# A change to a kernel

A Trainium2 kernel in raw Bass. Each change is traced through the code before it is run; then its result is given, and at the end why.

## The inputs

From the reference program:

~~~python
D_MODEL = 1024
BATCH = 1
SEQ = 256
DEPTH = 1
D_MIX = D_MODEL
HGRN_WIDTH = (3 * D_MIX) // 4
HGRN_DK = 128
HGRN_HEADS = HGRN_WIDTH // HGRN_DK
HGRN_DV = HGRN_WIDTH // HGRN_HEADS
HGRN_CHUNK = 64
ATTN_WIDTH = D_MIX - HGRN_WIDTH
ATTN_HEAD_DIM = 64
ATTN_HEADS = ATTN_WIDTH // ATTN_HEAD_DIM
ROT_DIM = ATTN_HEAD_DIM // 4
ROPE_THETA = 500000.0
MOBA_BLOCK = 256
MOBA_TOPK = 3
Q_BLOCK = 128
N_EXPERTS = 32
TOP_K = 4
D_FF = D_MODEL
SWIGLU_ALPHA = 1.702
SWIGLU_LIMIT = 7.0
MOE_BLOCK = 256
N_MOD = 6
RMS_EPS = 1e-6
D_PROJ = 4 * HGRN_WIDTH + 3 * ATTN_WIDTH
kernel_name = "hymba_hgrn2_moba_moe_block"
_drawn_inputs = setup_inputs
def setup_inputs(seed: int = 0) -> dict:
    key = jax.random.key(seed)
    ks = jax.random.split(key, 20)
    f32 = jnp.float32
    nrm = lambda k, shape, s: jax.random.normal(k, shape, f32) * s
    x = jax.random.normal(ks[0], (BATCH, SEQ, D_MODEL), f32)
    c = jax.random.normal(ks[1], (BATCH, D_MODEL), f32)
    offset = jax.random.randint(ks[2], (BATCH, 1), 0, 4096, dtype=jnp.int32)
    positions = offset + jnp.arange(SEQ, dtype=jnp.int32)[None, :]
    return {
        "x": x,
        "c": c,
        "positions": positions,
        "w_ada": nrm(ks[3], (DEPTH, D_MODEL, N_MOD * D_MODEL), 0.5 * D_MODEL ** -0.5),
        "b_ada": nrm(ks[4], (DEPTH, N_MOD * D_MODEL), 0.02),
        "norm1_g": 1.0 + nrm(ks[5], (DEPTH, D_MODEL), 0.02),
        "w_in": nrm(ks[6], (DEPTH, D_MODEL, D_PROJ), D_MODEL ** -0.5),
        "hgrn_lb_logits": nrm(ks[7], (DEPTH + 1, HGRN_WIDTH), 0.5),
        "hgrn_norm_g": 1.0 + nrm(ks[8], (DEPTH, HGRN_DV), 0.02),
        "attn_norm_g": 1.0 + nrm(ks[9], (DEPTH, ATTN_HEAD_DIM), 0.02),
        "w_out": nrm(ks[10], (DEPTH, D_MIX, D_MODEL), D_MIX ** -0.5),
        "norm2_g": 1.0 + nrm(ks[11], (DEPTH, D_MODEL), 0.02),
        "w_router": nrm(ks[12], (DEPTH, D_MODEL, N_EXPERTS), D_MODEL ** -0.5),
        "b_router": nrm(ks[13], (DEPTH, N_EXPERTS), 0.01),
        "w_gate_up": nrm(ks[14], (DEPTH, N_EXPERTS, D_MODEL, 2 * D_FF), D_MODEL ** -0.5),
        "b_gate_up": nrm(ks[15], (DEPTH, N_EXPERTS, 2 * D_FF), 0.02),
        "w_down": nrm(ks[16], (DEPTH, N_EXPERTS, D_FF, D_MODEL), D_FF ** -0.5),
        "b_down": nrm(ks[17], (DEPTH, N_EXPERTS, D_MODEL), 0.02),
        "final_norm_g": 1.0 + nrm(ks[18], (D_MODEL,), 0.02),
    }
def setup_inputs(seed=0):
    import zlib
    import numpy as np
    out = dict(_drawn_inputs(seed))
    spreads = {}
    factors = {'norm1_g': 5.565,
     'hgrn_lb_logits': 3.691,
     'hgrn_norm_g': 7.068,
     'attn_norm_g': 40.224,
     'norm2_g': 16.255,
     'b_router': 29.782,
     'b_gate_up': 30.618,
     'b_down': 64.0,
     'final_norm_g': 8.311}
    for name, (base, spread) in spreads.items():
        noise = np.random.default_rng([zlib.crc32(name.encode()), seed]).standard_normal(out[name].shape)
        drawn = base * np.exp(spread * noise) if base else spread * noise
        out[name] = __import__('jax').numpy.asarray(drawn.astype(out[name].dtype))
    for name, factor in factors.items():
        out[name] = (out[name] * factor).astype(out[name].dtype)
    return out
~~~

## The kernel

This version passes the check below. Parts that the changes do not touch are left out, as marked.

~~~python
import math
from contextlib import ExitStack
import numpy as np
import concourse.bass as bass
from concourse import mybir
F32 = mybir.dt.float32
F32R = mybir.dt.float32r
I32 = mybir.dt.int32
U32 = mybir.dt.uint32
U8 = mybir.dt.uint8
ALU = mybir.AluOpType
ACT = mybir.ActivationFunctionType
AX = mybir.AxisListType
P = 128
D = 1024
T = 256
TT = T // P
KC = D // P
HEADS = 6
HW_ = HEADS * P
AH = 4
HD = 64
AW = AH * HD
ROT = HD // 4
HALF = ROT // 2
THETA = 500000.0
NE = 32
TOPK = 4
FF = D
CAP = 64
PASSES = T // CAP
EPS = 1e-6
ALPHA = 1.702
LIMIT = 7.0
U = 2048
SLOTS = 12
PRE = 4
GU_UNITS = 4
NU = 12
F32_UNIT = 10
SPLIT = [u for u in range(NU) if u != F32_UNIT]
BUFS = 3
BUF = {u: u % BUFS for u in SPLIT}
SG = {"a": slice(0, 4), "b": slice(2, 4)}
AT = {"a": slice(0, 4), "b": slice(4, 6)}
WIN_UNITS = 15
CG = 256
NEG = -1e30
MOD_BANKS = (6, 7, 0, 1, 2)
ROWS = 3 * KC + 2 * HEADS
def stream_plan():
    plan = [("ada1", k) for k in range(KC)]
    for j in range(WIN_UNITS):
        plan += [("win", j), ("ada2", j)]
    plan.append(("ada2", WIN_UNITS))
    plan += [("wout", j) for j in range(D // CG)]
    return plan
def decoder_block(nc, x, c, positions, w_ada, b_ada, norm1_g, w_in, lb_logits, hgrn_g, attn_g,
# ... lines 59 to 65 left out
    with ExitStack() as ctx:
        def sb(name, shape, dt=F32):
            return ctx.enter_context(nc.sbuf_tensor(name, shape, dt))
        def sem(name):
            return ctx.enter_context(nc.semaphore(name))
        ps = ctx.enter_context(nc.psum_tensor("ps", [P, 8 * 512], F32))
        def bank(b, n=1):
            return ps[:, b * 512:(b + n) * 512]
        ring = sb("ring", [P, SLOTS * U])
        whi = sb("whi", [P, BUFS, U], F32R)
        with nc.sbuf_tensor("ht", [P, KC, T], F32) as ht:
            pass
        wlo = sb("wlo", [P, BUFS, U], F32R)
        xg = sb("xg", [P, KC, 2, CAP], F32R)
        at = sb("at", [P, 6, 2, CAP], F32R)
        xs = sb("xs", [P, TT, D])
        hb = sb("hb", [P, TT, D])
        mod = sb("mod", [P, 4, D])
        yacc = sb("yacc", [P, TT, D])
        def slot(s):
            return ring[:, s * U:(s + 1) * U]
        arena_at = [PRE * U]
        def arena(n):
            a = arena_at[0]
            arena_at[0] += n
            assert arena_at[0] <= SLOTS * U
            return ring[:, a:a + n]
# ... lines 93 to 117 left out
        guT = sb("guT", [P, 8, CAP])
        sgz = sb("sgz", [P, 4, 2, CAP])
        pe_ = sb("pe_", [P, TT, CAP])
        gts = sb("gts", [P, T])
        bgu = sb("bgu", [P, NE, 16])
        posx = sb("posx", [P, TT, PASSES * NE + 1])
# ... lines 124 to 126 left out
        ident = sb("ident", [P, P])
# ... lines 128 to 130 left out
        iota_s = sb("iota_s", [P, TT, CAP])
# ... lines 132 to 134 left out
        count_i = sb("count_i", [P, 1], I32)
        sg = sgz[:, :, 0, :]
# ... lines 137 to 144 left out
        sums = small[:, 24:36]
# ... lines 146 to 161 left out
        outs = mod[:, 2, :]
        gate2 = mod[:, 3, :]
        gfin = hb[:, 1, :]
        ld = {n: sem("ld_" + n) for n in
              "x c pos rows ada2_bias bgu hg ag wr br g2 bdown gfin".split()}
        raw = [sem(f"raw{s}") for s in range(SLOTS)]
        sig = {n: sem("s_" + n) for n in
               """ident consts masks_iota csil colsT ada1 a1 lb_max lb_done bguT bgu_read ssq rsq rstd rs1
               h1 h1T h1T_act h1T_dve sin_arg sins rot aT aT_copied sc_even sc sc_read sc_ready expd pT pT_copied
               o_att o_att_read aatt_ms aatt_sq cross cross_copied oh oh_sq oh_ms oh_rs oh_read hg_read hg_cat
               oT oT_act oT_dve ada2 mod_copied g2_read acc0 x1 ssq2 rms2 rs2 h2 h2T h2T_act h2T_dve logits v8 e4 gates
               routed cum bd y_zero npass out_rms out_ssq out_rs fin stored ofin""".split()}
        win_sig = sem("win_sig")
        act_evac = sem("act_evac")
        ada1_dve = sem("ada1_dve")
# ... lines 177 to 189 left out
        hi_rdy = sem("hi_rdy")
        lo_rdy = sem("lo_rdy")
        used = sem("used")
        m = {n: sem("m_" + n) for n in
             """xg_hi xg ga p pg gt gt_cp gua_cp gub_cp ta tb bias_a bias_b g_a g_b sig_a sig_b
             a_a a_b ah_a ah_b al_a al_b cb0 cb1 y0 y1 out_cp u_a u_b t""".split()}
        def buffer_user(u):
            before = [v for v in SPLIT if v < u and BUF[v] == BUF[u]]
            return before[-1] + 1 + NU if before else max(v for v in SPLIT if BUF[v] == BUF[u]) + 1
# ... lines 199 to 202 left out
        def landed(eng, key):
            n = place[key]
            eng.wait_ge(raw[n % PRE], 16 * (n // PRE + 1))
        def used_by(eng, key):
            kind, j = key
            s = {"ada1": ada1_dve, "win": win_pe, "wout": wout_pe, "ada2": ada_dve}[kind]
            eng.wait_ge(s, j + 1)
# ... lines 210 to 214 left out
        def unit_src(kind, j):
            if kind == "ada1":
                return ada_v[0, :, j, 0:U]
            if kind == "ada2":
                return ada_v[0, :, j % KC, U * (1 + j // KC):U * (2 + j // KC)]
            if kind == "win":
                return win_v[0, :, :, win_col[j]:win_col[j] + CG]
            return wout_v[0, :, :, CG * j:CG * (j + 1)]
        def model_chunk(k):
            return slice(k // 2 * 2 * P + k % 2, (k // 2 + 1) * 2 * P, 2)
        def expert_load(sp, e, u):
            dst = slot(u)
            if u < 2 * GU_UNITS:
                half, k2 = u // GU_UNITS, u % GU_UNITS
                src = w_gate_up[0, e, k2 * 2 * P:(k2 + 1) * 2 * P, :]
                src = src.rearrange("(p k) (g n) -> p (k g) n", p=P, g=2)[:, :, half * 512:(half + 1) * 512]
                sp.dma_start(dst.rearrange("p (k n) -> p k n", k=4), src).then_inc(raw[u], 16)
            else:
                k2 = u - 2 * GU_UNITS
                src = w_down[0, e, k2 * 2 * P:(k2 + 1) * 2 * P, :].rearrange("(k p) n -> p k n", p=P)
                sp.dma_start(dst.rearrange("p (k n) -> p k n", k=2), src).then_inc(raw[u], 16)
# ... lines 236 to 288 left out
        def _(pool):
            own = [0]
            def link(ins):
                own[0] += 1
                ins.then_inc(pool_c, 1)
                pool.wait_ge(pool_c, own[0])
# ... lines 295 to 335 left out
                return
            pool.wait_ge(sig["g2_read"], 1)
            pool.memset(yacc[:, :, :], 0.0).then_inc(sig["y_zero"], 1)
            pool.wait_ge(sig["npass"], 1)
            turns = pool.value_load(count_i[0:1, 0:1], min_val=NE, max_val=NE * PASSES)
            with pool.Fori(0, turns) as i:
                e = pool.snap(i & (NE - 1))
# ... lines 343 to 348 left out
        def _(act):
            own = [0]
            def link(ins):
                own[0] += 1
                ins.then_inc(act_c, 1)
                act.wait_ge(act_c, own[0])
            A = nc.scalar.activation
# ... lines 356 to 392 left out
            def half_copy(name):
                act.wait_ge(sig[name], 1)
                nc.scalar.copy(ht[:, 0:KC // 2, :].rearrange("p k t -> p (k t)"), bank(4, 2)).then_inc(sig[name + "_act"], 1)
# ... lines 396 to 433 left out
            for j in range(8):
                act.wait_ge(sig["ada2"], j + 1)
                nc.scalar.copy(mod[:, j // 2, (j % 2) * 512:(j % 2 + 1) * 512], bank(MOD_BANKS[j % 5])).then_inc(sig["mod_copied"], 1)
            half_copy("oT")
            if debug:
                return
            act.wait_ge(sig["hg_cat"], TT)
            act.dma_start(yacc[:, 0, :], norm2_g.to_broadcast([P, D])).then_inc(ld["g2"], 16)
            for j in range(D // CG):
                act.wait_ge(sig["x1"], j + 1)
                if j:
                    act.wait_ge(sig["ssq2"], TT * j)
                for t in range(TT):
                    A(tmp2[:, t * CG:(t + 1) * CG], xs[:, t, j * CG:(j + 1) * CG], ACT.Square,
                      accum_out=ssq4[:, t, j:j + 1]).then_inc(sig["ssq2"], 1)
            act.dma_start(mod[0:NE, 0, :], b_down[0]).then_inc(ld["bdown"], 16)
            act.wait_ge(sig["rms2"], 1)
            A(rstd, rstd, ACT.Sqrt).then_inc(sig["rs2"], 1)
            half_copy("h2T")
            act.wait_ge(sig["v8"], 1)
            A(e4, e4, ACT.Exp).then_inc(sig["e4"], 1)
            act.wait_ge(m["ga"], 1)
            nc.scalar.copy(xg[:, :, 0, :], bank(5).rearrange("p (k s) -> p k s", k=KC)).then_inc(m["xg_hi"], 1)
            act.wait_ge(sig["bd"], 1)
            turns = act.value_load(count_i[0:1, 0:1], min_val=NE, max_val=NE * PASSES)
            def hi(i, u):
                act.wait_ge(raw[u], i * 16 + (raw_base[u] + 16))
                act.wait_ge(used, i * NU + buffer_user(u))
                nc.scalar.copy(whi[:, BUF[u], :], slot(u)).then_inc(hi_rdy, 1)
            def silu_part(i, s):
                act.wait_ge(m["g_" + s], i + 1)
                A(sg, guT[:, 0:4, :], ACT.Sigmoid, scale=ALPHA).then_inc(m["sig_" + s], 1)
            def act_hi(i, s):
                act.wait_ge(m["a_" + s], i + 1)
                nc.scalar.copy(at[:, AT[s], 0, :], sg[:, SG[s], :]).then_inc(m["ah_" + s], 1)
            def first_part(i):
                hi(i, 0)
                act.wait_ge(m["gt"], i + 1)
                nc.scalar.copy(gts[:, :], ps[:, 4 * 512:4 * 512 + T]).then_inc(m["gt_cp"], 1)
                hi(i, 1)
                act.wait_ge(used, i * NU + NU)
                nc.scalar.copy(outs, bank(6, 2)).then_inc(m["out_cp"], 1)
                for u in range(2, 6):
                    hi(i, u)
                act.wait_ge(used, i * NU + (NU + GU_UNITS))
                nc.scalar.copy(gu_a, bank(0, 2)).then_inc(m["gua_cp"], 1)
                for u in range(6, 9):
                    hi(i, u)
            def second_part(i):
                silu_part(i, "a")
                act_hi(i, "a")
                hi(i, 9)
                act.wait_ge(used, i * NU + (NU + 2 * GU_UNITS))
                nc.scalar.copy(gu_b, bank(2, 2)).then_inc(m["gub_cp"], 1)
                act.wait_ge(m["ga"], i + 2)
                nc.scalar.copy(xg[:, :, 0, :], bank(5).rearrange("p (k s) -> p k s", k=KC)).then_inc(m["xg_hi"], 1)
                hi(i, 11)
                silu_part(i, "b")
                act_hi(i, "b")
            first_part(0)
            with act.Fori(0, act.snap(turns - 1)) as i:
                second_part(i)
                first_part(act.snap(i + 1))
            second_part(act.snap(turns - 1))
            act.wait_ge(m["gt"], turns + 1)
            nc.scalar.copy(gts[:, :], ps[:, 4 * 512:4 * 512 + T]).then_inc(m["gt_cp"], 1)
            act.wait_ge(used, turns * NU + NU)
            nc.scalar.copy(outs, bank(6, 2)).then_inc(m["out_cp"], 1)
            act.dma_start(gfin, final_g.rearrange("(a d) -> a d", a=1).to_broadcast([P, D])).then_inc(ld["gfin"], 16)
            for n, t in enumerate((1, 0)):
                act.wait_ge(sig["ofin"], n + 1)
                A(hb[:, 0, :], xs[:, t, :], ACT.Square,
                  accum_out=ssq[:, t:t + 1]).then_inc(sig["out_ssq"], 1)
                act.wait_ge(sig["out_rms"], n + 1)
                A(rstd[:, t:t + 1], rstd[:, t:t + 1], ACT.Sqrt).then_inc(sig["out_rs"], 1)
        @block.tensor
        def _(pe):
            mm = nc.tensor.matmul
            def turn_all(src, name, ready):
                for t in range(TT):
                    pe.wait_ge(ready, t + 1)
                    for k in range(KC):
                        last = nc.tensor.transpose(ps[:, 2048 + k * T + t * P:2048 + k * T + (t + 1) * P],
                                                   src[:, t, k * P:(k + 1) * P], ident[:, :])
                last.then_inc(sig[name], 1)
# ... lines 519 to 547 left out
            def attention_turn():
                pe.wait_ge(sct_done, 2)
                pe.wait_ge(sig["rot"], 1)
                for ch in range(4):
                    for t in range(TT):
                        last = nc.tensor.transpose(ps[:, 3 * 512 + ch * T + t * P:3 * 512 + ch * T + (t + 1) * P],
                                                   aqk[:, t * 2 * AW + ch * P:t * 2 * AW + (ch + 1) * P], ident[:, :])
                last.then_inc(sig["aT"], 1)
# ... lines 556 to 568 left out
            def attention_pt():
                pe.wait_ge(sct_done, 6)
                pe.wait_ge(sig["expd"], 1)
                for j in range(12):
                    last = nc.tensor.transpose(ps[:, 3 * 512 + j * P:3 * 512 + (j + 1) * P], pb[:, j, :], ident[:, :])
                last.then_inc(sig["pT"], 1)
            def attention_out():
                pe.wait_ge(sig["pT_copied"], 1)
                for h in range(AH):
                    o = ps[:, 3 * 512 + h * HD:3 * 512 + (h + 1) * HD]
                    mm(o, pt[:, h, :], av[:, 0, h * HD:(h + 1) * HD], start=True, stop=True)
                    o = ps[:, 3 * 512 + AW + h * HD:3 * 512 + AW + (h + 1) * HD]
                    for s in range(TT):
                        last = mm(o, pt[:, 4 + 2 * h + s, :], av[:, s, h * HD:(h + 1) * HD],
                                  start=(s == 0), stop=(s == 1))
                last.then_inc(sig["o_att"], 1)
# ... lines 585 to 675 left out
                    last = mm(ps[:, t * NE:(t + 1) * NE], ht[:, k, t * P:(t + 1) * P], wr[:, k, :],
                              start=(k == 0), stop=(k == KC - 1))
            last.then_inc(sig["logits"], 1)
            pe.wait_ge(ld["bdown"], 16)
            for n in range(2):
                last = mm(bank(6 + n), ident[0:NE, :], mod[0:NE, 0, n * 512:(n + 1) * 512], start=True, stop=True)
            last.then_inc(sig["bd"], 1)
            pe.wait_ge(sig["routed"], 1)
            mm(ps[:, 512:512 + NE], tri[:, :], msk[:, 0, :], start=True, stop=True)
            mm(ps[:, 512 + NE:512 + 2 * NE], tri[:, :], msk[:, 1, :], start=True, stop=False)
            mm(ps[:, 512 + NE:512 + 2 * NE], ones[:, :], msk[:, 0, :], start=False, stop=True)
            mm(ps[:, 512 + 2 * NE:512 + 3 * NE], ones[:, :], msk[:, 0, :], start=True, stop=False)
            mm(ps[:, 512 + 2 * NE:512 + 3 * NE], ones[:, :], msk[:, 1, :], start=False, stop=True).then_inc(sig["cum"], 1)
            pe.wait_ge(sig["gates"], 1)
            for t in range(TT):
                last = nc.tensor.transpose(ps[:, 4 * 512 + t * P:4 * 512 + (t + 1) * P], gate_pad[:, t, :], ident[:, :])
            last.then_inc(m["gt"], 1)
            def gather():
                for k in range(KC):
                    for t in range(TT):
                        last = mm(ps[:, 5 * 512 + k * CAP:5 * 512 + (k + 1) * CAP], hb[:, t, model_chunk(k)],
                                  pe_[:, t, :], start=(t == 0), stop=(t == TT - 1))
                last.then_inc(m["ga"], 1)
            def turn_gates():
                for t in range(TT):
                    last = nc.tensor.transpose(ps[:, 4 * 512 + t * P:4 * 512 + (t + 1) * P],
                                               pg[:, t, :, :].rearrange("p a s -> p (a s)"), ident[:, :])
                last.then_inc(m["gt"], 1)
            def combine(t):
                for n in range(2):
                    last = mm(bank((2, 6)[t] + n), gts[:, t * P:(t + 1) * P], outs[:, n * 512:(n + 1) * 512],
                              start=True, stop=True)
                last.then_inc(m["cb%d" % t], 1)
            def turn_gu(src, name):
                for ch in range(8):
                    last = mm(ps[:, 4 * 512 + ch * CAP:4 * 512 + (ch + 1) * CAP], src[:, ch * P:(ch + 1) * P],
                              twin[:, :], start=True, stop=True)
                last.then_inc(m[name], 1)
            pe.wait_ge(m["p"], 1)
            gather()
            pe.wait_ge(sig["npass"], 1)
            turns = pe.value_load(count_i[0:1, 0:1], min_val=NE, max_val=NE * PASSES)
            with pe.Fori(0, turns) as i:
                def unit(u, b0, lhs, first, k0):
                    for part, w in ((0, whi[:, BUF[u], :]), (1, wlo[:, BUF[u], :])):
                        pe.wait_ge((hi_rdy, lo_rdy)[part], i * len(SPLIT) + (SPLIT.index(u) + 1 + part * len(SPLIT)))
                        for k in range(2):
                            for n in range(2):
                                last = mm(bank(b0 + n), lhs[:, k0 + k, :, :].rearrange("p a s -> p (a s)"),
                                          w[:, (2 * k + n) * 512:(2 * k + n + 1) * 512],
                                          start=(first and part == 0 and k == 0),
                                          stop=(u % GU_UNITS == GU_UNITS - 1 and part == 1 and k == 1))
                    last.then_inc(used, 1)
                def unit_f32(u):
                    pe.wait_ge(raw[u], i * 16 + (raw_base[u] + 16))
                    for k in range(2):
                        for n in range(2):
                            last = mm(bank(6 + n), sgz[:, k, :, :].rearrange("p a s -> p (a s)"),
                                      slot(u)[:, (2 * k + n) * 512:(2 * k + n + 1) * 512],
                                      start=False, stop=False)
                    last.then_inc(used, 1)
                pe.wait_ge(m["xg"], i + 1)
                unit(0, 0, xg, True, 0)
                pe.wait_ge(m["out_cp"], i + 1)
# ... lines 740 to 773 left out
        def _(dve):
            own = [0]
            V = nc.vector
            def link(ins):
                own[0] += 1
                ins.then_inc(dve_c, 1)
                dve.wait_ge(dve_c, own[0])
            def mean_to_rsqrt(dst, src, n, done, sqrt_sem):
                V.tensor_scalar(dst, src, 1.0 / n, EPS, ALU.mult, ALU.add).then_inc(sig[done], 1)
                dve.wait_ge(sig[sqrt_sem], 1)
                link(V.reciprocal(dst, dst))
            V.memset(sums[:, 0:1], 0.0).then_inc(used, NU)
            V.memset(sums[:, 1:2], 0.0).then_inc(lo_rdy, len(SPLIT))
            V.memset(mod[:, :, :], 0.0).then_inc(sig["acc0"], 1)
            dve.wait_ge(sig["csil"], 1)
            link(V.tensor_tensor(csil, csil, crow, ALU.mult))
            for k in range(KC):
                landed(dve, ("ada1", k))
                w = slot(place[("ada1", k)] % PRE)
                if k == 0:
                    V.tensor_scalar(ada1, w, csil[:, 0:1], None, ALU.mult).then_inc(ada1_dve, 1)
                else:
                    V.scalar_tensor_tensor(out=ada1, in0=w, scalar=csil[:, k:k + 1], in1=ada1,
# ... lines 797 to 862 left out
            def half_copy(name):
                dve.wait_ge(sig[name], 1)
                V.tensor_copy(ht[:, KC // 2:KC, :].rearrange("p k t -> p (k t)"), bank(6, 2)).then_inc(sig[name + "_dve"], 1)
            dve.wait_ge(ld["ada2_bias"], 16)
            def accumulate(j):
                landed(dve, ("ada2", j))
                a = mod[:, 2 * (j // KC):2 * (j // KC) + 2, :].rearrange("p a d -> p (a d)")
                V.scalar_tensor_tensor(out=a, in0=slot(place[("ada2", j)] % PRE), scalar=csil[:, j % KC:j % KC + 1],
                                       in1=a, op0=ALU.mult, op1=ALU.add).then_inc(ada_dve, 1)
                dve.wait_ge(ada_dve, j + 1)
# ... lines 873 to 915 left out
            def merge(lv):
                b0 = 3 * (lv % 2)
                for g in range(2):
                    dve.wait_ge(lev_done[g], lv + 1)
                if lv:
                    dve.wait_ge(sct_done, lv)
                V.copy_predicated(sct.rearrange("p (j n) -> p j n", n=P),
                                  masks[:, lv, :].unsqueeze(1).to_broadcast([P, 12, P]),
                                  bank(b0, 3).rearrange("p (j n) -> p j n", n=P)).then_inc(sct_done, 1)
# ... lines 925 to 954 left out
            def softmax_sum():
                dve.wait_ge(sig["expd"], 1)
                late = pb[:, 4:12, :].rearrange("p (h s) n -> p h (s n)", h=AH)
                V.tensor_reduce(asum[:, 0:4], pb[:, 0:4, :], AX.X, ALU.add)
                link(V.tensor_reduce(asum[:, 4:8], late, AX.X, ALU.add))
                link(V.reciprocal(amax, asum))
            oa = pb.rearrange("p b s -> p (b s)")[:, 0:512].rearrange("p (j d) -> p j d", d=HD)
            ob = pb.rearrange("p b s -> p (b s)")[:, 512:1024].rearrange("p (j d) -> p j d", d=HD)
            def attention_norm():
                dve.wait_ge(sig["o_att"], 1)
                V.tensor_tensor(oa, bank(3).rearrange("p (j d) -> p j d", d=HD),
                                amax.unsqueeze(2).to_broadcast([P, 8, HD]), ALU.mult).then_inc(sig["o_att_read"], 1)
                dve.wait_ge(sig["o_att_read"], 1)
                link(V.tensor_tensor(ob, oa, oa, ALU.mult))
                link(V.tensor_reduce(asum, ob, AX.X, ALU.add))
                V.tensor_scalar(asum, asum, 1.0 / HD, EPS, ALU.mult, ALU.add).then_inc(sig["aatt_ms"], 1)
            def attention_cat():
                dve.wait_ge(sig["aatt_sq"], 1)
                link(V.reciprocal(asum, asum))
                link(V.tensor_tensor(oa, oa, asum.unsqueeze(2).to_broadcast([P, 8, HD]), ALU.mult))
                for t in range(TT):
                    V.tensor_tensor(hb[:, t, HW_:D].rearrange("p (h d) -> p h d", h=AH), oa[:, 4 * t:4 * t + 4, :],
                                    agrow.unsqueeze(1).to_broadcast([P, AH, HD]), ALU.mult)
# ... lines 978 to 1030 left out
            for j in range(D // CG):
# ... lines 1032 to 1035 left out
                xv = xs[:, :, j * CG:(j + 1) * CG]
                V.tensor_tensor(xv, xv, mv, ALU.add).then_inc(sig["x1"], 1)
                dve.wait_ge(sig["x1"], j + 1)
                if not debug:
                    link(V.tensor_tensor(hb[:, :, j * CG:(j + 1) * CG], xv,
                                         mod[:, 2, j * CG:(j + 1) * CG].unsqueeze(1).to_broadcast([P, TT, CG]), ALU.mult))
            if debug:
                return
            dve.wait_ge(sig["ssq2"], TT * (D // CG))
            link(V.tensor_reduce(ssq, ssq4, AX.X, ALU.add))
            mean_to_rsqrt(rstd, ssq, D, "rms2", "rs2")
            for t in range(TT):
                V.scalar_tensor_tensor(out=hb[:, t, :], in0=hb[:, t, :], scalar=rstd[:, t:t + 1], in1=mod[:, 1, :],
                                       op0=ALU.mult, op1=ALU.add).then_inc(sig["h2"], 1)
            half_copy("h2T")
            dve.wait_ge(sig["logits"], 1)
            dve.wait_ge(ld["br"], 16)
            lg = tmp2[:, 0:TT * NE].rearrange("p (t e) -> p t e", t=TT)
            V.memset(gate_pad, 0.0)
# ... lines 1055 to 1058 left out
            V.tensor_tensor(e4, v8[:, :, 0:TOPK], v8[:, :, 0:1].to_broadcast([P, TT, TOPK]),
                            ALU.subtract).then_inc(sig["v8"], 1)
            V.max_index(ismall[:, 0:8], v8[:, 0, :], lg[:, 0, :])
            link(V.max_index(ismall[:, 8:16], v8[:, 1, :], lg[:, 1, :]))
            link(V.tensor_copy(idf, ismall[:, :].rearrange("p (t k) -> p t k", t=TT)))
            hot = tmp2[:, 0:TT * TOPK * NE].rearrange("p (t k e) -> p t k e", t=TT, k=TOPK)
            link(V.tensor_tensor(hot, iota_e[:, :].unsqueeze(1).unsqueeze(1).to_broadcast([P, TT, TOPK, NE]),
                                 idf[:, :, 0:TOPK].unsqueeze(3).to_broadcast([P, TT, TOPK, NE]), ALU.is_equal))
            V.tensor_reduce(msk[:, :, :], hot.rearrange("p t k e -> p t e k"), AX.X, ALU.add).then_inc(sig["routed"], 1)
            dve.wait_ge(sig["e4"], 1)
            link(V.tensor_reduce(esum, e4, AX.X, ALU.add))
# ... lines 1070 to 1073 left out
            V.tensor_copy(gate_pad[:, :, 0:NE], gate[:, :, :]).then_inc(sig["gates"], 1)
            dve.wait_ge(sig["cum"], 1)
            cum = ps[:, 512:512 + 2 * NE].rearrange("p (t e) -> p t e", t=TT)
            pos = tmp2[:, 256:256 + TT * NE].rearrange("p (t e) -> p t e", t=TT)
            link(V.tensor_tensor(pos, cum, msk[:, :, :], ALU.mult))
            V.tensor_reduce(cnt[:, 0:1], ps[:, 512 + 2 * NE:512 + 3 * NE], AX.X, ALU.max)
            for p_ in range(PASSES):
                last = V.tensor_scalar(posx[:, :, p_ * NE:(p_ + 1) * NE], pos, -1.0 - CAP * p_, None, ALU.add)
            link(last)
            for p_ in range(1, PASSES):
                last = V.tensor_scalar(cnt[:, p_:p_ + 1], cnt[:, 0:1], p_ * CAP + 0.5, float(NE), ALU.is_gt, ALU.mult)
            link(last)
            link(V.tensor_reduce(cnt[:, 0:1], cnt[:, 1:PASSES], AX.X, ALU.add))
            V.tensor_scalar(count_i[:, :], cnt[:, 0:1], float(NE), None, ALU.add).then_inc(sig["npass"], 1)
            dve.wait_ge(sig["y_zero"], 1)
            def one_hot(i):
                col = posx[:, :, i:i + 1] if isinstance(i, int) else posx[:, :, bass.ds(i, 1)]
                V.tensor_tensor(pe_[:, :, :], iota_s[:, :, :], col.to_broadcast([P, TT, CAP]),
                                ALU.is_equal).then_inc(m["p"], 1)
            one_hot(0)
            dve.wait_ge(m["xg_hi"], 1)
            g5 = bank(5).rearrange("p (k s) -> p k s", k=KC)
            V.tensor_tensor(xg[:, :, 1, :], g5, xg[:, :, 0, :].bitcast(F32), ALU.subtract).then_inc(m["xg"], 1)
            dve.wait_ge(sig["npass"], 1)
            turns = dve.value_load(count_i[0:1, 0:1], min_val=NE, max_val=NE * PASSES)
            with dve.Fori(0, turns) as i:
                e = dve.snap(i & (NE - 1))
                def lo(u):
                    dve.wait_ge(hi_rdy, i * len(SPLIT) + (SPLIT.index(u) + 1))
                    dve.wait_ge(used, i * NU + buffer_user(u))
                    V.tensor_tensor(wlo[:, BUF[u], :], slot(u), whi[:, BUF[u], :].bitcast(F32),
                                    ALU.subtract).then_inc(lo_rdy, 1)
                def half_in(s, h):
                    dve.wait_ge(m["t" + s], i + 1)
                    bias = bgu[:, bass.ds(e, 1), :].rearrange("p a (g c) -> p (a g) c", g=2)[:, :, 4 * h:4 * h + 4]
                    V.tensor_tensor(guT[:, :, :].rearrange("p (g c) s -> p g c s", g=2),
                                    bank(4).rearrange("p (g c s) -> p g c s", g=2, c=4),
                                    bias.unsqueeze(3).to_broadcast([P, 2, 4, CAP]), ALU.add).then_inc(m["bias_" + s], 1)
                    dve.wait_ge(m["bias_" + s], i + 1)
                    V.tensor_scalar(guT[:, 0:4, :], guT[:, 0:4, :], LIMIT, None, ALU.min).then_inc(m["g_" + s], 1)
                    V.tensor_scalar(guT[:, 4:8, :], guT[:, 4:8, :], LIMIT, -LIMIT, ALU.min, ALU.max).then_inc(m["u_" + s], 1)
                def half_act(s, h):
                    dve.wait_ge(m["u_" + s], i + 1)
                    V.scalar_tensor_tensor(out=guT[:, 4:8, :], in0=guT[:, 4:8, :], scalar=1.0, in1=guT[:, 0:4, :],
                                           op0=ALU.add, op1=ALU.mult).then_inc(m["t"], 1)
                    dve.wait_ge(m["t"], i * 2 + (h + 1))
                    dve.wait_ge(m["sig_" + s], i + 1)
                    V.tensor_tensor(sg, sg, guT[:, 4:8, :], ALU.mult).then_inc(m["a_" + s], 1)
                def half_lo(s):
                    dve.wait_ge(m["ah_" + s], i + 1)
                    V.tensor_tensor(at[:, AT[s], 1, :], sg[:, SG[s], :], at[:, AT[s], 0, :].bitcast(F32),
                                    ALU.subtract).then_inc(m["al_" + s], 1)
                for u in range(3):
                    lo(u)
                lo(3)
                dve.wait_ge(m["cb0"], i + 1)
                V.tensor_tensor(yacc[:, 0, :], yacc[:, 0, :], bank(2, 2), ALU.add).then_inc(m["y0"], 1)
                lo(4)
                dve.wait_ge(m["pg"], i + 1)
                one_hot(dve.snap(i + 1))
                for u in range(5, 8):
                    lo(u)
                half_in("a", 0)
                half_act("a", 0)
                dve.wait_ge(m["cb1"], i + 1)
                V.tensor_tensor(yacc[:, 1, :], yacc[:, 1, :], bank(6, 2), ALU.add).then_inc(m["y1"], 1)
                half_lo("a")
                lo(8)
                lo(9)
                dve.wait_ge(m["xg_hi"], i + 2)
                V.tensor_tensor(xg[:, :, 1, :], g5, xg[:, :, 0, :].bitcast(F32), ALU.subtract).then_inc(m["xg"], 1)
                half_in("b", 1)
                half_act("b", 1)
                half_lo("b")
                lo(11)
            for t in range(TT):
                dve.wait_ge(m["y%d" % t], turns)
                link(V.tensor_tensor(yacc[:, t, :], yacc[:, t, :], gate2, ALU.mult))
                link(V.tensor_tensor(xs[:, t, :], xs[:, t, :], yacc[:, t, :], ALU.add))
            for t in (1, 0):
                dve.wait_ge(m["cb%d" % t], turns + 1)
                link(V.tensor_tensor(yacc[:, t, :], bank((2, 6)[t], 2), gate2, ALU.mult))
                V.tensor_tensor(xs[:, t, :], xs[:, t, :], yacc[:, t, :], ALU.add).then_inc(sig["ofin"], 1)
            dve.wait_ge(ld["gfin"], 16)
            for n, t in enumerate((1, 0)):
                r_ = rstd[:, t:t + 1]
                dve.wait_ge(sig["out_ssq"], n + 1)
                V.tensor_scalar(r_, ssq[:, t:t + 1], 1.0 / D, EPS, ALU.mult, ALU.add).then_inc(sig["out_rms"], 1)
                dve.wait_ge(sig["out_rs"], n + 1)
                link(V.reciprocal(r_, r_))
                V.scalar_tensor_tensor(out=xs[:, t, :], in0=xs[:, t, :], scalar=r_, in1=gfin,
                                       op0=ALU.mult, op1=ALU.mult).then_inc(sig["fin"], 1)
_INS = ["x", "c", "positions", "w_ada", "b_ada", "norm1_g", "w_in", "hgrn_lb_logits", "hgrn_norm_g", "attn_norm_g",
        "w_out", "norm2_g", "w_router", "b_router", "w_gate_up", "b_gate_up", "w_down", "b_down", "final_norm_g"]
DEBUG = False
def kernel(**inputs):
# ... lines 1170 to 1173 left out
    for name in _INS:
        a = np.ascontiguousarray(inputs[name])
        arrays[f"in_{name}_dram"] = a
        args.append(nc.dram_tensor(f"in_{name}_dram", a.shape, mybir.dt.from_np(a.dtype), kind="ExternalInput").ap())
    args.append(nc.dram_tensor("out_dram", (1, T, D), F32, kind="ExternalOutput").ap())
# ... lines 1179 to 1182 left out
~~~

## The check

Each version is built for the chip and then run in the instruction-level simulator with its race detector on. The run must end, and the outputs must be finite and agree with the reference within bounds. A version can fail by a data race, a semaphore race, a deadlock, NaN or inf, wrong values, a read of memory that it has not written, or a refusal by the build. The simulator fills memory that was never written with NaN and refuses most reads of bytes that still belong to an earlier tile.

## Change 1, to the kernel above

~~~diff
--- before.py
+++ after.py
@@ -170,7 +170,7 @@
                h1 h1T h1T_act h1T_dve sin_arg sins rot aT aT_copied sc_even sc sc_read sc_ready expd pT pT_copied
                o_att o_att_read aatt_ms aatt_sq cross cross_copied oh oh_sq oh_ms oh_rs oh_read hg_read hg_cat
                oT oT_act oT_dve ada2 mod_copied g2_read acc0 x1 ssq2 rms2 rs2 h2 h2T h2T_act h2T_dve logits v8 e4 gates
-               routed cum bd y_zero npass out_rms out_ssq out_rs fin stored ofin""".split()}
+               routed cum s2_read y_zero npass out_rms out_ssq out_rs fin stored ofin""".split()}
         win_sig = sem("win_sig")
         act_evac = sem("act_evac")
         ada1_dve = sem("ada1_dve")
@@ -336,6 +336,8 @@
                 return
             pool.wait_ge(sig["g2_read"], 1)
             pool.memset(yacc[:, :, :], 0.0).then_inc(sig["y_zero"], 1)
+            pool.wait_ge(sig["s2_read"], D // CG)
+            pool.memset(outs, 0.0).then_inc(m["out_cp"], 1)
             pool.wait_ge(sig["npass"], 1)
             turns = pool.value_load(count_i[0:1, 0:1], min_val=NE, max_val=NE * PASSES)
             with pool.Fori(0, turns) as i:
@@ -446,15 +448,13 @@
                 for t in range(TT):
                     A(tmp2[:, t * CG:(t + 1) * CG], xs[:, t, j * CG:(j + 1) * CG], ACT.Square,
                       accum_out=ssq4[:, t, j:j + 1]).then_inc(sig["ssq2"], 1)
-            act.dma_start(mod[0:NE, 0, :], b_down[0]).then_inc(ld["bdown"], 16)
+            act.wait_ge(m["out_cp"], 1)
+            act.dma_start(outs[0:NE, :], b_down[0]).then_inc(ld["bdown"], 16)
             act.wait_ge(sig["rms2"], 1)
             A(rstd, rstd, ACT.Sqrt).then_inc(sig["rs2"], 1)
             half_copy("h2T")
             act.wait_ge(sig["v8"], 1)
             A(e4, e4, ACT.Exp).then_inc(sig["e4"], 1)
-            act.wait_ge(m["ga"], 1)
-            nc.scalar.copy(xg[:, :, 0, :], bank(5).rearrange("p (k s) -> p k s", k=KC)).then_inc(m["xg_hi"], 1)
-            act.wait_ge(sig["bd"], 1)
             turns = act.value_load(count_i[0:1, 0:1], min_val=NE, max_val=NE * PASSES)
             def hi(i, u):
                 act.wait_ge(raw[u], i * 16 + (raw_base[u] + 16))
@@ -466,14 +466,20 @@
             def act_hi(i, s):
                 act.wait_ge(m["a_" + s], i + 1)
                 nc.scalar.copy(at[:, AT[s], 0, :], sg[:, SG[s], :]).then_inc(m["ah_" + s], 1)
-            def first_part(i):
+            def first_part(i, first=False):
                 hi(i, 0)
                 act.wait_ge(m["gt"], i + 1)
                 nc.scalar.copy(gts[:, :], ps[:, 4 * 512:4 * 512 + T]).then_inc(m["gt_cp"], 1)
                 hi(i, 1)
-                act.wait_ge(used, i * NU + NU)
-                nc.scalar.copy(outs, bank(6, 2)).then_inc(m["out_cp"], 1)
-                for u in range(2, 6):
+                if first:
+                    hi(i, 2)
+                    act.wait_ge(m["ga"], 1)
+                    nc.scalar.copy(xg[:, :, 0, :], bank(5).rearrange("p (k s) -> p k s", k=KC)).then_inc(m["xg_hi"], 1)
+                else:
+                    act.wait_ge(used, i * NU + NU)
+                    nc.scalar.copy(outs, bank(6, 2)).then_inc(m["out_cp"], 1)
+                    hi(i, 2)
+                for u in range(3, 6):
                     hi(i, u)
                 act.wait_ge(used, i * NU + (NU + GU_UNITS))
                 nc.scalar.copy(gu_a, bank(0, 2)).then_inc(m["gua_cp"], 1)
@@ -490,7 +496,7 @@
                 hi(i, 11)
                 silu_part(i, "b")
                 act_hi(i, "b")
-            first_part(0)
+            first_part(0, first=True)
             with act.Fori(0, act.snap(turns - 1)) as i:
                 second_part(i)
                 first_part(act.snap(i + 1))
@@ -676,10 +682,6 @@
                     last = mm(ps[:, t * NE:(t + 1) * NE], ht[:, k, t * P:(t + 1) * P], wr[:, k, :],
                               start=(k == 0), stop=(k == KC - 1))
             last.then_inc(sig["logits"], 1)
-            pe.wait_ge(ld["bdown"], 16)
-            for n in range(2):
-                last = mm(bank(6 + n), ident[0:NE, :], mod[0:NE, 0, n * 512:(n + 1) * 512], start=True, stop=True)
-            last.then_inc(sig["bd"], 1)
             pe.wait_ge(sig["routed"], 1)
             mm(ps[:, 512:512 + NE], tri[:, :], msk[:, 0, :], start=True, stop=True)
             mm(ps[:, 512 + NE:512 + 2 * NE], tri[:, :], msk[:, 1, :], start=True, stop=False)
@@ -713,6 +715,7 @@
                 last.then_inc(m[name], 1)
             pe.wait_ge(m["p"], 1)
             gather()
+            pe.wait_ge(ld["bdown"], 16)
             pe.wait_ge(sig["npass"], 1)
             turns = pe.value_load(count_i[0:1, 0:1], min_val=NE, max_val=NE * PASSES)
             with pe.Fori(0, turns) as i:
@@ -1037,8 +1040,10 @@
                 V.tensor_tensor(xv, xv, mv, ALU.add).then_inc(sig["x1"], 1)
                 dve.wait_ge(sig["x1"], j + 1)
                 if not debug:
-                    link(V.tensor_tensor(hb[:, :, j * CG:(j + 1) * CG], xv,
-                                         mod[:, 2, j * CG:(j + 1) * CG].unsqueeze(1).to_broadcast([P, TT, CG]), ALU.mult))
+                    V.tensor_tensor(hb[:, :, j * CG:(j + 1) * CG], xv,
+                                    mod[:, 2, j * CG:(j + 1) * CG].unsqueeze(1).to_broadcast([P, TT, CG]),
+                                    ALU.mult).then_inc(sig["s2_read"], 1)
+                    dve.wait_ge(sig["s2_read"], j + 1)
             if debug:
                 return
             dve.wait_ge(sig["ssq2"], TT * (D // CG))
@@ -1048,6 +1053,10 @@
                 V.scalar_tensor_tensor(out=hb[:, t, :], in0=hb[:, t, :], scalar=rstd[:, t:t + 1], in1=mod[:, 1, :],
                                        op0=ALU.mult, op1=ALU.add).then_inc(sig["h2"], 1)
             half_copy("h2T")
+            def one_hot(i):
+                col = posx[:, :, i:i + 1] if isinstance(i, int) else posx[:, :, bass.ds(i, 1)]
+                V.tensor_tensor(pe_[:, :, :], iota_s[:, :, :], col.to_broadcast([P, TT, CAP]),
+                                ALU.is_equal).then_inc(m["p"], 1)
             dve.wait_ge(sig["logits"], 1)
             dve.wait_ge(ld["br"], 16)
             lg = tmp2[:, 0:TT * NE].rearrange("p (t e) -> p t e", t=TT)
@@ -1080,72 +1089,76 @@
             for p_ in range(PASSES):
                 last = V.tensor_scalar(posx[:, :, p_ * NE:(p_ + 1) * NE], pos, -1.0 - CAP * p_, None, ALU.add)
             link(last)
+            one_hot(0)
             for p_ in range(1, PASSES):
                 last = V.tensor_scalar(cnt[:, p_:p_ + 1], cnt[:, 0:1], p_ * CAP + 0.5, float(NE), ALU.is_gt, ALU.mult)
             link(last)
             link(V.tensor_reduce(cnt[:, 0:1], cnt[:, 1:PASSES], AX.X, ALU.add))
             V.tensor_scalar(count_i[:, :], cnt[:, 0:1], float(NE), None, ALU.add).then_inc(sig["npass"], 1)
             dve.wait_ge(sig["y_zero"], 1)
-            def one_hot(i):
-                col = posx[:, :, i:i + 1] if isinstance(i, int) else posx[:, :, bass.ds(i, 1)]
-                V.tensor_tensor(pe_[:, :, :], iota_s[:, :, :], col.to_broadcast([P, TT, CAP]),
-                                ALU.is_equal).then_inc(m["p"], 1)
-            one_hot(0)
-            dve.wait_ge(m["xg_hi"], 1)
-            g5 = bank(5).rearrange("p (k s) -> p k s", k=KC)
-            V.tensor_tensor(xg[:, :, 1, :], g5, xg[:, :, 0, :].bitcast(F32), ALU.subtract).then_inc(m["xg"], 1)
             dve.wait_ge(sig["npass"], 1)
             turns = dve.value_load(count_i[0:1, 0:1], min_val=NE, max_val=NE * PASSES)
-            with dve.Fori(0, turns) as i:
+            def lo(i, u):
+                dve.wait_ge(hi_rdy, i * len(SPLIT) + (SPLIT.index(u) + 1))
+                dve.wait_ge(used, i * NU + buffer_user(u))
+                V.tensor_tensor(wlo[:, BUF[u], :], slot(u), whi[:, BUF[u], :].bitcast(F32),
+                                ALU.subtract).then_inc(lo_rdy, 1)
+            def tokens_lo(n):
+                dve.wait_ge(m["xg_hi"], n)
+                V.tensor_tensor(xg[:, :, 1, :], bank(5).rearrange("p (k s) -> p k s", k=KC),
+                                xg[:, :, 0, :].bitcast(F32), ALU.subtract).then_inc(m["xg"], 1)
+            def half_in(i, s, h):
                 e = dve.snap(i & (NE - 1))
-                def lo(u):
-                    dve.wait_ge(hi_rdy, i * len(SPLIT) + (SPLIT.index(u) + 1))
-                    dve.wait_ge(used, i * NU + buffer_user(u))
-                    V.tensor_tensor(wlo[:, BUF[u], :], slot(u), whi[:, BUF[u], :].bitcast(F32),
-                                    ALU.subtract).then_inc(lo_rdy, 1)
-                def half_in(s, h):
-                    dve.wait_ge(m["t" + s], i + 1)
-                    bias = bgu[:, bass.ds(e, 1), :].rearrange("p a (g c) -> p (a g) c", g=2)[:, :, 4 * h:4 * h + 4]
-                    V.tensor_tensor(guT[:, :, :].rearrange("p (g c) s -> p g c s", g=2),
-                                    bank(4).rearrange("p (g c s) -> p g c s", g=2, c=4),
-                                    bias.unsqueeze(3).to_broadcast([P, 2, 4, CAP]), ALU.add).then_inc(m["bias_" + s], 1)
-                    dve.wait_ge(m["bias_" + s], i + 1)
-                    V.tensor_scalar(guT[:, 0:4, :], guT[:, 0:4, :], LIMIT, None, ALU.min).then_inc(m["g_" + s], 1)
-                    V.tensor_scalar(guT[:, 4:8, :], guT[:, 4:8, :], LIMIT, -LIMIT, ALU.min, ALU.max).then_inc(m["u_" + s], 1)
-                def half_act(s, h):
-                    dve.wait_ge(m["u_" + s], i + 1)
-                    V.scalar_tensor_tensor(out=guT[:, 4:8, :], in0=guT[:, 4:8, :], scalar=1.0, in1=guT[:, 0:4, :],
-                                           op0=ALU.add, op1=ALU.mult).then_inc(m["t"], 1)
-                    dve.wait_ge(m["t"], i * 2 + (h + 1))
-                    dve.wait_ge(m["sig_" + s], i + 1)
-                    V.tensor_tensor(sg, sg, guT[:, 4:8, :], ALU.mult).then_inc(m["a_" + s], 1)
-                def half_lo(s):
-                    dve.wait_ge(m["ah_" + s], i + 1)
-                    V.tensor_tensor(at[:, AT[s], 1, :], sg[:, SG[s], :], at[:, AT[s], 0, :].bitcast(F32),
-                                    ALU.subtract).then_inc(m["al_" + s], 1)
+                dve.wait_ge(m["t" + s], i + 1)
+                bias = bgu[:, bass.ds(e, 1), :].rearrange("p a (g c) -> p (a g) c", g=2)[:, :, 4 * h:4 * h + 4]
+                V.tensor_tensor(guT[:, :, :].rearrange("p (g c) s -> p g c s", g=2),
+                                bank(4).rearrange("p (g c s) -> p g c s", g=2, c=4),
+                                bias.unsqueeze(3).to_broadcast([P, 2, 4, CAP]), ALU.add).then_inc(m["bias_" + s], 1)
+                dve.wait_ge(m["bias_" + s], i + 1)
+                V.tensor_scalar(guT[:, 0:4, :], guT[:, 0:4, :], LIMIT, None, ALU.min).then_inc(m["g_" + s], 1)
+                V.tensor_scalar(guT[:, 4:8, :], guT[:, 4:8, :], LIMIT, -LIMIT, ALU.min, ALU.max).then_inc(m["u_" + s], 1)
+            def half_act(i, s, h):
+                dve.wait_ge(m["u_" + s], i + 1)
+                V.scalar_tensor_tensor(out=guT[:, 4:8, :], in0=guT[:, 4:8, :], scalar=1.0, in1=guT[:, 0:4, :],
+                                       op0=ALU.add, op1=ALU.mult).then_inc(m["t"], 1)
+                dve.wait_ge(m["t"], i * 2 + (h + 1))
+                dve.wait_ge(m["sig_" + s], i + 1)
+                V.tensor_tensor(sg, sg, guT[:, 4:8, :], ALU.mult).then_inc(m["a_" + s], 1)
+            def half_lo(i, s):
+                dve.wait_ge(m["ah_" + s], i + 1)
+                V.tensor_tensor(at[:, AT[s], 1, :], sg[:, SG[s], :], at[:, AT[s], 0, :].bitcast(F32),
+                                ALU.subtract).then_inc(m["al_" + s], 1)
+            def add_share(i, t):
+                dve.wait_ge(m["cb%d" % t], i + 1)
+                V.tensor_tensor(yacc[:, t, :], yacc[:, t, :], bank((2, 6)[t], 2), ALU.add).then_inc(m["y%d" % t], 1)
+            def first_part(i):
                 for u in range(3):
-                    lo(u)
-                lo(3)
-                dve.wait_ge(m["cb0"], i + 1)
-                V.tensor_tensor(yacc[:, 0, :], yacc[:, 0, :], bank(2, 2), ALU.add).then_inc(m["y0"], 1)
-                lo(4)
+                    lo(i, u)
+            def second_part(i):
+                lo(i, 3)
+                add_share(i, 0)
+                lo(i, 4)
                 dve.wait_ge(m["pg"], i + 1)
                 one_hot(dve.snap(i + 1))
                 for u in range(5, 8):
-                    lo(u)
-                half_in("a", 0)
-                half_act("a", 0)
-                dve.wait_ge(m["cb1"], i + 1)
-                V.tensor_tensor(yacc[:, 1, :], yacc[:, 1, :], bank(6, 2), ALU.add).then_inc(m["y1"], 1)
-                half_lo("a")
-                lo(8)
-                lo(9)
-                dve.wait_ge(m["xg_hi"], i + 2)
-                V.tensor_tensor(xg[:, :, 1, :], g5, xg[:, :, 0, :].bitcast(F32), ALU.subtract).then_inc(m["xg"], 1)
-                half_in("b", 1)
-                half_act("b", 1)
-                half_lo("b")
-                lo(11)
+                    lo(i, u)
+                half_in(i, "a", 0)
+                half_act(i, "a", 0)
+                add_share(i, 1)
+                half_lo(i, "a")
+                lo(i, 8)
+                lo(i, 9)
+                tokens_lo(i + 2)
+                half_in(i, "b", 1)
+                half_act(i, "b", 1)
+                half_lo(i, "b")
+                lo(i, 11)
+            first_part(0)
+            tokens_lo(1)
+            with dve.Fori(0, dve.snap(turns - 1)) as i:
+                second_part(i)
+                first_part(dve.snap(i + 1))
+            second_part(dve.snap(turns - 1))
             for t in range(TT):
                 dve.wait_ge(m["y%d" % t], turns)
                 link(V.tensor_tensor(yacc[:, t, :], yacc[:, t, :], gate2, ALU.mult))
~~~

### Trace

1. The hunks in order.
- Semaphores: `bd` becomes `s2_read`.
- Pool: waits `s2_read` >= 4, memsets `outs` (`mod[:, 2, :]`), increments `out_cp`.
- ACT prelude: waits `out_cp` >= 1 and loads `b_down` into `outs[0:NE, :]`. The `ga` wait, the first `xg` copy and the `bd` wait leave the place before `value_load`.
- ACT `first_part(0, first=True)`: runs `hi` 0, 1, 2, then the `ga` wait and `xg` copy. It skips the copy of banks 6 and 7.
- PE: the two `bd` matmuls go. The `bdown` wait moves behind `gather()`.
- DVE: the product with `mod[:, 2]` increments `s2_read`. `one_hot(0)` moves ahead of the `cnt` chain. The turn loop is split into `first_part` / `second_part`, peeled once.

2. Does `outs` hold the right bytes for turn 0? Before, `ident[0:NE, :]` times `b_down` gave rows 0..31 = `b_down` and rows 32..127 = 0 in banks 6 and 7, copied to `outs`. Now the memset gives 0 in 128 rows and the DMA fills rows 0..31 over all 1024 columns. The contents are the same.

3. Can the memset overtake a reader of `mod[:, 2]`? The DVE products run for j = 0..3, each incrementing `s2_read`, and Pool waits for 4. GpSimd may write this SBUF tensor. The DMA is issued after `out_cp` >= 1, so it follows the memset. The PE waits `ld["bdown"]` >= 16 before its loop and `out_cp` >= 1 in it. The full 16 means all data has landed, as the Trainium skill's DMA page states. That chain is ordered.

4. Do the `out_cp` counts still fit? The Pool increment makes 1, where ACT's turn 0 copy did before. ACT's next copy is `first_part(1)`, which makes 2 and waits `used` >= 24. ACT itself has passed `out_cp` >= 1, so increments cannot swap. A middle turn 5 makes 6. The final copy makes turns + 1. Two engines increment the semaphore, but in a fixed order.

5. Could ACT's new `out_cp` wait close a cycle? Pool needs `g2_read` and four `s2_read`. The printed DVE lines reach the fourth without waiting for a later ACT step: `ssq2` is awaited after the loop. ACT has issued the `g2` load earlier. No cycle appears there.

6. ACT's new prelude order, with the removed waits listed. The lines are now `act.wait_ge(sig["v8"], 1)`, then `A(e4, e4, ACT.Exp)`, then `turns = act.value_load(count_i[0:1, 0:1], ...)`. Removed in front of the load are `m["ga"]` >= 1 and `sig["bd"]` >= 1. What ordered ACT's read of `count_i` before? The DVE wrote `count_i` with `then_inc(sig["npass"], 1)`, then issued `one_hot(0)`, which increments `m["p"]`. The PE waited `m["p"]` >= 1 and gathered, incrementing `ga`, and ACT waited for `ga`. So `ga` was the ordering edge from the count to ACT. `bd` never said anything about the count.

7. Does any remaining wait replace that edge? `v8` is incremented by the DVE at the `e4` subtraction, before `max_index`, `hot`, `routed`, `gates`, `pos`, `posx` and the `cnt` reductions. `count_i` is written last of these. Pool, PE and DVE each have `wait_ge(sig["npass"], 1)` before their own `value_load`; ACT has none. `h2T`, `rms2` and `out_cp` all lie earlier still. So nothing orders ACT's read with the DVE's write of `count_i`.

8. Which comes first in practice? After `e4` the DVE must still reduce `esum`, fill `gate_pad`, wait for `cum`, and run `pos`, `cnt`, four `posx` operations, `one_hot(0)`, three comparisons and another reduction. ACT has only the load left. The DVE even waits for ACT's `e4` before most of this. The read therefore runs ahead of the write on any ordinary schedule, and ACT's loop bound is not the routed count. No printed write to `count_i` precedes it. The moved `ga` wait in `first_part(0)` is after the load and cannot help.

9. Would an ordering through `ga` as it stands now suffice anyway? `one_hot(0)` now precedes the `count_i` write, so even `ga` >= 1 no longer implies `npass`. The PE itself is safe through its explicit `npass` wait.

10. `one_hot(0)` moved: it reads `posx` columns behind `link(last)` of the four `posx` writes. `link` waits for the last, and the queue is FIFO. `iota_s` was ready as before. The `cnt` scalars go to another tensor, and `cnt[:, 0:1]` was written before the same link. This holds.

11. Earlier `hi` and `lo`: `whi` has its own storage. `wlo` begins where `ht` was: 8 * 256 = 2048 floats, exactly buffer 0. Its last reader is the logits matmul, and the DVE waited `logits` >= 1 before any `lo`. Units 0, 1, 2 at turn 0 need `used` >= 10, 11, 12, and the memset gives 12. Unit 3 needs 13, which comes after PE unit 0. That needs `xg` >= 1, produced by `tokens_lo(1)` from ACT's copy before `hi(0, 3)`. No cycle.

12. Loop peel on the DVE: `first_part(0)`, then for i = 0..turns-2 `second_part(i)` and `first_part(i+1)`, then `second_part(turns-1)`. For 32 turns every unit keeps its old position: 11 `lo` per turn, and `lo(5, 0)` waits `hi_rdy` >= 56. `tokens_lo(i + 2)` waits the same value as before. `half_in` takes `e` from `i & 31`. Nothing is lost.

13. Weighing: the bias load, the `out_cp` counts, the reordered splits and the peeled loop close. ACT's `value_load` of `count_i` has lost its only ordering with the DVE write. The same access could surface as a read of unwritten bytes or a wrong trip count. The basic fault is a read and a write of one SBUF word that nothing orders, present on every schedule, so a data race report is the forecast.

Verdict before the run: it fails with a data race (chance of passing: 4 in 100).

### Result

The version read memory that it had not written, or went out of bounds.

~~~text
RuntimeError: Attempt to read data for sbuf tensor count_i (id: 35) accessed memory that's uninitialized
~~~

## Why change 1 failed

Another version passed the same check. Against the failing version (the hunks that bear on the fault; 6 others are left out):

~~~diff
--- before.py
+++ after.py
@@ -455,7 +455,6 @@
             half_copy("h2T")
             act.wait_ge(sig["v8"], 1)
             A(e4, e4, ACT.Exp).then_inc(sig["e4"], 1)
-            turns = act.value_load(count_i[0:1, 0:1], min_val=NE, max_val=NE * PASSES)
             def hi(i, u):
                 act.wait_ge(raw[u], i * 16 + (raw_base[u] + 16))
                 act.wait_ge(used, i * NU + buffer_user(u))
@@ -497,6 +496,8 @@
                 silu_part(i, "b")
                 act_hi(i, "b")
             first_part(0, first=True)
+            act.wait_ge(sig["npass"], 1)
+            turns = act.value_load(count_i[0:1, 0:1], min_val=NE, max_val=NE * PASSES)
             with act.Fori(0, act.snap(turns - 1)) as i:
                 second_part(i)
                 first_part(act.snap(i + 1))
~~~

The fault is that ACT reads `count_i` before the DVE has stored it. Change 1 removed `act.wait_ge(m["ga"], 1)` and its copy from in front of `turns = act.value_load(count_i[0:1, 0:1], ...)`. The last wait before the load became `sig["v8"]`, followed only by the `Exp`.

The only printed write of `count_i` is `V.tensor_scalar(count_i[:, :], ...).then_inc(sig["npass"], 1)`. The DVE reaches it after waiting for that `Exp` through `sig["e4"]`, then for `cum`, then after the `posx` and `cnt` work. `count_i` is a separate allocation, so its word is still unwritten when ACT reads it.

The message names the tensor but no engine. It is ACT's load: Pool, PE and DVE each wait `npass` first, and ACT's is the only read of `count_i` from whose front change 1 takes the ordering wait.

The repair deletes the early load and puts `act.wait_ge(sig["npass"], 1)` and the load after `first_part(0, first=True)`. That cures the ordering rather than silencing the check. The deciding rules are the check's stated refusal of unwritten reads and the overview page's statement that engines synchronise only through semaphores.

A chip would be harmed too: ACT would take a stale word as its trip count while the other engines use the real one. Wrong values or a hang could follow (not run).

The trace in hindsight. Steps 6 to 8 found the cause; step 13 named the wrong report. It let "a read and a write of one SBUF word that nothing orders" outrank "read of unwritten bytes", assuming without a check that the race report would come first.

Step 8 had already written "No printed write to `count_i` precedes it" and that the DVE waits for `e4`, which ACT increments immediately before its load. With `count_i = sb("count_i", [P, 1], I32)` as its own tensor, the executed read meets unwritten bytes at once, while the conflicting write is still far off.

Step 11 has a false number: units 0, 1 and 2 at turn 0 need `used` >= 10, 8 and 12. Units 1, 4 and 7 share buffer 1 because unit 10 is not in `SPLIT`, so `buffer_user(1)` is 8. The initial 12 covers all three, and its conclusion stands.

The trace named no second fault.

To carry over. When a wait is moved away from a `value_load`, check which remaining wait follows the store of that word. If the word's first and only store comes later on the likely schedule, forecast an uninitialised read ahead of a race report.
